# A change to a kernel

A Trainium2 kernel in Tile. Each change is traced through the code before it is run; then its result is given, and at the end why.

## The reference

~~~python
import math
import jax, jax.numpy as jnp
from jax import lax
import numpy as np
D_MODEL = 2048
BATCH = 1
SEQ = 256
DEPTH = 1
N_HEADS = 16
QK_NOPE_DIM = 128
ROPE_DIM = 64
V_HEAD_DIM = 128
Q_LORA_RANK = 512
KV_LORA_RANK = 512
MLA_WIDTH = N_HEADS * V_HEAD_DIM
CONV_WIDTH = D_MODEL
CONV_K = 3
ROPE_THETA = 10000.0
RMS_EPS = 1e-6
BLOCK_Q = 128
IN_SPLIT = [
    Q_LORA_RANK,
    KV_LORA_RANK,
    ROPE_DIM,
    MLA_WIDTH,
    CONV_WIDTH,
    CONV_WIDTH,
    CONV_WIDTH,
    CONV_WIDTH,
    D_MODEL,
    D_MODEL,
]
IN_TOTAL = sum(IN_SPLIT)
kernel_name = "hybrid_mla_shortconv_gated_merge"
def _rmsnorm(x, g):
    xf = x.astype(jnp.float32)
    r = lax.rsqrt(jnp.mean(xf * xf, axis=-1, keepdims=True) + RMS_EPS)
    return (xf * r * g.astype(jnp.float32)).astype(x.dtype)
def _rope_tables(positions):
    inv_freq = ROPE_THETA ** (-jnp.arange(0, ROPE_DIM, 2, dtype=jnp.float32) / ROPE_DIM)
    ang = positions.astype(jnp.float32)[..., None] * inv_freq
    return jnp.cos(ang), jnp.sin(ang)
def _apply_rope(x, cos, sin):
    xf = x.astype(jnp.float32)
    x1, x2 = jnp.split(xf, 2, axis=-1)
    out = jnp.concatenate([x1 * cos - x2 * sin, x1 * sin + x2 * cos], axis=-1)
    return out.astype(x.dtype)
def _causal_mla_attention(q_nope, q_rope, k_nope, k_rope, v):
    b, s, h, _ = q_nope.shape
    nb = s // BLOCK_Q
    scale = 1.0 / math.sqrt(QK_NOPE_DIM + ROPE_DIM)
    qn_blocks = q_nope.reshape(b, nb, BLOCK_Q, h, QK_NOPE_DIM).transpose(1, 0, 2, 3, 4)
    qr_blocks = q_rope.reshape(b, nb, BLOCK_Q, h, ROPE_DIM).transpose(1, 0, 2, 3, 4)
    key_pos = jnp.arange(s, dtype=jnp.int32)
    def one_block(args):
        qn, qr, blk = args
        sc = (jnp.einsum('bqhd,bkhd->bhqk', qn, k_nope)
              + jnp.einsum('bqhr,bkr->bhqk', qr, k_rope)).astype(jnp.float32) * scale
        q_pos = blk * BLOCK_Q + jnp.arange(BLOCK_Q, dtype=jnp.int32)
        mask = key_pos[None, :] <= q_pos[:, None]
        sc = jnp.where(mask[None, None], sc, -jnp.inf)
        p = jax.nn.softmax(sc, axis=-1).astype(v.dtype)
        return jnp.einsum('bhqk,bkhd->bqhd', p, v)
    out = lax.map(one_block, (qn_blocks, qr_blocks, jnp.arange(nb, dtype=jnp.int32)))
    return out.transpose(1, 0, 2, 3, 4).reshape(b, s, h, V_HEAD_DIM)
def setup_inputs(seed: int = 0) -> dict:
    key = jax.random.key(seed)
    ks = jax.random.split(key, 16)
    f32 = jnp.float32
    def w(k, shape, fan_in):
        return jax.random.normal(k, shape, f32) * (fan_in ** -0.5)
    def gain(k, n):
        return 1.0 + 0.02 * jax.random.normal(k, (n,), f32)
    x = jax.random.normal(ks[0], (BATCH, SEQ, D_MODEL), f32)
    start = jax.random.randint(ks[1], (BATCH, 1), 0, 1024, dtype=jnp.int32)
    positions = start + jnp.arange(SEQ, dtype=jnp.int32)[None, :]
    return {
        "x": x,
        "positions": positions,
        "pre_norm_g": gain(ks[2], D_MODEL),
        "w_in": w(ks[3], (D_MODEL, IN_TOTAL), D_MODEL),
        "q_a_norm_g": gain(ks[4], Q_LORA_RANK),
        "w_q_b": w(ks[5], (Q_LORA_RANK, N_HEADS * (QK_NOPE_DIM + ROPE_DIM)), Q_LORA_RANK),
        "kv_a_norm_g": gain(ks[6], KV_LORA_RANK),
        "w_kv_b": w(ks[7], (KV_LORA_RANK, N_HEADS * (QK_NOPE_DIM + V_HEAD_DIM)), KV_LORA_RANK),
        "conv_w": w(ks[8], (CONV_K, CONV_WIDTH), CONV_K),
        "w_o_mla": w(ks[9], (MLA_WIDTH, D_MODEL), MLA_WIDTH),
        "w_o_conv": w(ks[10], (CONV_WIDTH, D_MODEL), CONV_WIDTH),
        "w_out": w(ks[11], (D_MODEL, D_MODEL), D_MODEL),
        "post_norm_g": gain(ks[12], D_MODEL),
    }
def reference(x, positions, pre_norm_g, w_in, q_a_norm_g, w_q_b, kv_a_norm_g, w_kv_b,
              conv_w, w_o_mla, w_o_conv, w_out, post_norm_g):
    b, s, _ = x.shape
    cos, sin = _rope_tables(positions)
    for _layer in range(DEPTH):
        h = _rmsnorm(x, pre_norm_g)
        proj = jnp.einsum('bsd,de->bse', h, w_in)
        cuts = [int(c) for c in np.cumsum(IN_SPLIT)[:-1]]
        (q_a, c_kv, k_rope, z_mla, c_in, b_gate, c_gate, z_conv,
         g_mla, g_conv) = jnp.split(proj, cuts, axis=-1)
        q = jnp.einsum('bsr,re->bse', _rmsnorm(q_a, q_a_norm_g), w_q_b)
        q = q.reshape(b, s, N_HEADS, QK_NOPE_DIM + ROPE_DIM)
        q_nope, q_rope = q[..., :QK_NOPE_DIM], q[..., QK_NOPE_DIM:]
        kv = jnp.einsum('bsr,re->bse', _rmsnorm(c_kv, kv_a_norm_g), w_kv_b)
        kv = kv.reshape(b, s, N_HEADS, QK_NOPE_DIM + V_HEAD_DIM)
        k_nope, v = kv[..., :QK_NOPE_DIM], kv[..., QK_NOPE_DIM:]
        q_rope = _apply_rope(q_rope, cos[:, :, None, :], sin[:, :, None, :])
        k_rope = _apply_rope(k_rope, cos, sin)
        attn = _causal_mla_attention(q_nope, q_rope, k_nope, k_rope, v)
        attn = attn.reshape(b, s, MLA_WIDTH) * jax.nn.silu(z_mla)
        y_mla = jnp.einsum('bse,ed->bsd', attn, w_o_mla)
        u = c_gate * c_in
        u_pad = jnp.pad(u, ((0, 0), (CONV_K - 1, 0), (0, 0)))
        conv = sum(conv_w[k] * u_pad[:, k:k + s] for k in range(CONV_K))
        y_conv = jnp.einsum('bse,ed->bsd', b_gate * conv * jax.nn.silu(z_conv), w_o_conv)
        merged = jax.nn.sigmoid(g_mla) * y_mla + jax.nn.sigmoid(g_conv) * y_conv
        out = jnp.einsum('bsd,de->bse', merged, w_out)
        x = x + _rmsnorm(out, post_norm_g)
    return x
_drawn_inputs = setup_inputs
def setup_inputs(seed=0):
    import zlib
    import numpy as np
    out = dict(_drawn_inputs(seed))
    spreads = {}
    factors = {'q_a_norm_g': 8.0, 'kv_a_norm_g': 8.0, 'post_norm_g': 4.103}
    for name, (base, spread) in spreads.items():
        noise = np.random.default_rng([zlib.crc32(name.encode()), seed]).standard_normal(out[name].shape)
        drawn = base * np.exp(spread * noise) if base else spread * noise
        out[name] = __import__('jax').numpy.asarray(drawn.astype(out[name].dtype))
    for name, factor in factors.items():
        out[name] = (out[name] * factor).astype(out[name].dtype)
    return out
~~~

## The kernel

This version passes the check below. Parts that the changes do not touch are left out, as marked.

~~~python
import math
from contextlib import ExitStack
import numpy as np
import concourse.bass as bass
import concourse.tile as tile
from concourse import mybir
from concourse._compat import with_exitstack
from concourse.masks import make_causal_mask, make_identity
F32 = mybir.dt.float32
F32R = mybir.dt.float32r
I32 = mybir.dt.int32
AF = mybir.ActivationFunctionType
ALU = mybir.AluOpType
PSUM = bass.MemoryType.PSUM
P = 128
S = 256
NT = S // P
D = 2048
# ... lines 19 to 49 left out
def _parts_exact(bits, n):
# ... lines 51 to 53 left out
    for _ in range(n):
# ... lines 55 to 57 left out
        out.append(float(c))
# ... lines 59 to 65 left out
def tile_layer(ctx: ExitStack, tc: tile.TileContext, xw, w0, xb, x, pos, pvec, post_g, wc, wz, wcv, wkr, wqk, wqr, wv, cwr, wsq, xf, out):
# ... lines 67 to 79 left out
    dram = ctx.enter_context(tc.tile_pool(name="dram", bufs=1, space=bass.MemoryType.DRAM))
    plan = []
    def add(ap, width=UNIT):
        plan.append((ap, width))
# ... lines 84 to 89 left out
    for h in range(H):
        g, second = divmod(h, HG)
        if g + 1 < NG:
            made[h].append(("a" if second else "r", g + 1))
# ... lines 94 to 101 left out
    for i, j in order:
        if i == "z":
            u_gate[j // 4][j % 4] = add(wz[j // 4, j % 4])
        elif i in ("a", "r", "v"):
# ... lines 106 to 112 left out
    out_order = [(c, k) for c in range(2) for k in range(3)] + [(0, 3), (1, 3)]
    out_order += [(c, k) for c in (2, 3) for k in range(4)]
    u_out = {ck: add(wsq[4, ck[0], ck[1]]) for ck in out_order}
    raws, splits, early = {}, {}, {}
    done = {"raw": 0, "split": 0}
    def load_raw(i):
# ... lines 119 to 124 left out
        elif i in (1, 2):
# ... lines 126 to 135 left out
    def split_unit(i):
        t, w = raws.pop(i), plan[i][1]
        parts = []
        if i == u_kr:
            t = t[:, :w].rearrange("p (k c) -> p k c", k=KD)
            for h in range(2):
# ... lines 142 to 145 left out
                parts.append(both.rearrange("p k j c -> p k (j c)"))
# ... lines 147 to 157 left out
        for h in range(0, w, HALF):
            n = min(HALF, w - h)
            if u_out[3, 0] <= i < u_out[3, 3]:
                both = sraw.tile([P, 2, HALF], F32R, name=f"whl{i}_{h}", tag=SRAW[len(last_parts) % 3], bufs=2)
                last_parts.append(both)
# ... lines 163 to 167 left out
            parts.append((hi, lo))
# ... lines 169 to 179 left out
    def take(i):
        ahead(i)
        return pieces(splits.pop(i))
# ... lines 183 to 251 left out
    lat_f = {n: at_f[:, 4 * i : 4 * i + 4, :].rearrange("p (t k) s -> p t (k s)", t=NT) for i, n in enumerate(("qa", "ckv"))}
# ... lines 253 to 255 left out
    for i, area in enumerate((cv_f[:, :n, :], cv_f[:, n : 2 * n, :], at_f[:, H - n :, :])):
        early[u_qa[3 + i]] = area.rearrange("p k s -> p (k s)")
# ... lines 258 to 262 left out
    def turned(src, via, n, far=None, queue=nc.gpsimd):
# ... lines 264 to 266 left out
        if far is None:
            far = dram.tile([P, P * n], F32, name="far", tag=f"far{n}", bufs=4)[:, :]
# ... lines 269 to 280 left out
    def split_scaled(dst, src, k):
        if k < 3:
            a = nc.vector.tensor_scalar(dst[:, k, :S], src, col("pre_g", k), None, op0=ALU.mult)
# ... lines 284 to 286 left out
        tc.keep_in_program_order(
            nc.vector.scalar_tensor_tensor(
                dst[:, k, S:], src, col("pre_g", k), dst[:, k, :S].bitcast(F32), op0=ALU.mult, op1=ALU.subtract
            )
        )
    def squares(name, chunks):
        ss = temp(f"ss_{name}", (P, NT), tag="rms_s")
        for t, (src, junk) in enumerate(chunks):
# ... lines 295 to 302 left out
    def input_norm():
        ss = squares("x", [(x_tok[:, t, :], x_tok[:, t, :]) for t in range(NT)])
        v = temp("v_x", (P, NT), tag="rms_v")
        nc.vector.tensor_scalar(v[:, :], ss[:, :], 1.0 / D, EPS, op0=ALU.mult, op1=ALU.add)
        inverse_root(r_col[:, :], v[:, :])
        nc.vector.tensor_tensor(r_sq[:, :], r_col[:, :], r_col[:, :], op=ALU.mult)
# ... lines 309 to 311 left out
        far = dram.tile([NT, S // NT], F32, name="far_r")
# ... lines 313 to 324 left out
    def rows(dst):
        tc.keep_in_program_order(nc.vector.tensor_tensor(dst, dst, r_x[:, :], op=ALU.mult))
    tables_pi = temp("ta_i", (P, SQ), I32, 1)
    def tables():
# ... lines 329 to 335 left out
        scale(r[:, :], y[:, :], col("freq"), None, op0=ALU.mult)
        def less(r, n, c):
            scale(y[:, :], n[:, :], c, None, op0=ALU.mult)
# ... lines 339 to 341 left out
        scale(y[:, :], r[:, :], inv, None, op0=ALU.mult)
# ... lines 343 to 347 left out
        scale(n1[:, :], r[:, :], inv, small, op0=ALU.mult, op1=ALU.add)
# ... lines 349 to 351 left out
        yield
        lim = float(np.nextafter(np.float32(math.pi), np.float32(0)))
        tc.keep_in_program_order(nc.vector.tensor_scalar(r[:, :], r[:, :], lim, -lim, op0=ALU.min, op1=ALU.max))
        nc.vector.scalar_tensor_tensor(y[:, :], r[:, :], -1.0, r[:, :], op0=ALU.mult, op1=ALU.max)
        tc.keep_in_program_order(nc.scalar.activation(n2[:, :], r[:, :], AF.Sin))
        tc.keep_in_program_order(nc.scalar.activation(n1[:, :], y[:, :], AF.Sin, bias=hpi[:, :], scale=-1.0))
        yield
# ... lines 359 to 361 left out
        for dst, src in ((cos_t, n1), (sin_t, n2)):
# ... lines 363 to 366 left out
            else:
                tc.keep_in_program_order(
                    nc.gpsimd.tensor_scalar(dst[32:64, :], dst[quarter, :], -1.0, None, op0=ALU.mult)
                )
            copied(dst[64:, :], dst[half, :])
        yield
    def rope(src, dst, keep=False):
        a, b = temp("rp_a", bufs=1), temp("rp_b", bufs=1)
        first = nc.vector.tensor_tensor(a[:, :], src, cos_t[:, :], op=ALU.mult)
        if keep:
            tc.keep_in_program_order(first)
        for q in range(4):
            i, o = slice(32 * q, 32 * q + 32), slice(32 * (q ^ 1), 32 * (q ^ 1) + 32)
            nc.vector.tensor_tensor(b[o, :], src[i, :], sin_t[i, :], op=ALU.mult)
        nc.vector.tensor_tensor(dst, a[:, :], b[:, :], op=ALU.add)
    def latent_products(pss, k, w, wk):
        cols = [x_both[:, k, o : o + P] for o in (0, P, S, S + P)]
        wh, wl_ = w(wk, R)
        for i, ws, first, last in ((0, wh, True, False), (2, wh, False, False), (0, wl_, False, True)):
            for t in range(NT):
                matmul(
                    pss[t][:, :], cols[i + t], ws, start=first and k == 0, stop=last and k == KD - 1
                )
    def latent_norm(name, pss, then=None):
        f = lat_f[name]
        ss = squares(name, [(pss[t][:, :], f[:, t, :]) for t in range(NT)])
        v, r = temp(f"v_{name}", (P, NT), tag="rms_v"), temp(f"r_{name}", (P, NT), tag="rms_r")
        nc.vector.scalar_tensor_tensor(v[:, :], ss[:, :], 1.0 / R, r_sq[:, :], op0=ALU.mult, op1=ALU.mult)
# ... lines 395 to 398 left out
        nc.vector.tensor_tensor(r[:, :], r[:, :], r_col[:, :], op=ALU.mult)
        far = dram.tile([P, NT * R], F32, name=f"far_{name}")
        for t in range(NT):
            nc.scalar.activation(f[:, t, :], pss[t][:, :], AF.Copy, scale=r[:, t : t + 1])
# ... lines 403 to 407 left out
    def latent_split(name, both, g):
        f = lat_f[name].rearrange("p t (i k x) -> p k t i x", i=4, k=KR)
        for k in range(KR):
            hi, lo = (both[:, k, o : o + S].rearrange("p (t i x) -> p t i x", t=NT, i=4) for o in (0, S))
            tc.keep_in_program_order(nc.scalar.activation(hi, f[:, k], AF.Copy, scale=col(g, k)))
            tc.keep_in_program_order(
                nc.vector.scalar_tensor_tensor(lo, f[:, k], col(g, k), hi.bitcast(F32), op0=ALU.mult, op1=ALU.subtract)
# ... lines 415 to 417 left out
    for i in range(KD // 2):
# ... lines 419 to 421 left out
        w = take(u_qa[i])
# ... lines 423 to 425 left out
    for i in range(4):
        w = take(u_ckv[i])
# ... lines 428 to 454 left out
    def narrow(names, w, j, src, **kw):
        pss = [bank(n, **kw) for n in names]
        blocks = [
            (ps, w((j + i) * KR + k, P), src[:, k, :], k == 0, k == KR - 1)
            for i, ps in enumerate(pss) for k in range(KR)
        ]
        first_parts(blocks)
        def rest():
            second_parts(blocks)
            for ps in pss:
                f = temp("f")
                whole(f[:, :], ps)
                yield f
        return rest
    def group_a(g, together=False):
        w = take(u_grp["a", g])
# ... lines 471 to 473 left out
        yield
# ... lines 475 to 479 left out
        for j, f in enumerate(fs):
            split_act(qn[0][:, j, :], qn[1][:, j, :], f[:, :])
        for j, f in enumerate((k or keys())()):
            split_act(kn[:, 0, j, :], kn[:, 1, j, :], f[:, :])
        groups["a", g] = qn, kn
    def group_r(g):
        kw = {} if g else {"tag": "cv", "bufs": 2}
        rest = narrow([f"qr{g}"], take(u_grp["r", g]), 0, qa, **kw)
        yield
# ... lines 489 to 495 left out
    def group_v(v):
        vv = pair("vv", (P, NT, HV * DV))
        w = take(u_grp["v", v])
# ... lines 499 to 505 left out
        yield
# ... lines 507 to 527 left out
    def softmax(h, sc, wide_sc, behind):
# ... lines 529 to 545 left out
        nc.vector.tensor_scalar(nb[:, :], mx[:, :], -SCALE, None, op0=ALU.mult)
# ... lines 547 to 553 left out
        for t in range(NT):
            o = slice(t * P, (2 * t + 1) * P)
            nc.vector.tensor_scalar(p[:, o], p[:, o], rs[:, t : t + 1], None, op0=ALU.mult)
# ... lines 557 to 564 left out
    def values(h, pt):
# ... lines 566 to 572 left out
        yield
# ... lines 574 to 579 left out
        nc.vector.tensor_tensor(at, f[:, :].rearrange("p (t i x) -> p t i x", t=NT, i=4), at, op=ALU.mult)
        if j == HV - 1:
            g = h // HV
            tc.keep_in_program_order(
                nc.gpsimd.dma_start(out=far_at[g][:, :], in_=at_f[:, 4 * g : 4 * g + 4, :].rearrange("p k s -> p (k s)"))
            )
    at_t = at_f[:, :, :].rearrange("p (v t k) s -> p v t (k s)", v=NV, t=NT)
    far_at, far_cv, far_m = (
        [dram.tile([P, NT * 512], F32, name=f"far_{n}{g}") for g in range(4)] for n in ("at", "cv", "m")
    )
    z_ps = {}
    def quarter(pss, w, i):
        for t in range(NT):
            for k4 in range(4):
                k = 4 * i + k4
                a = [x_both[:, k, o + t * P : o + (t + 1) * P] for o in (0, S)]
                product(pss[t][:, :], a, w(k4, 512), k == 0, k == KD - 1)
    def gates(v, i):
        if i == 0:
            z_ps["now"] = [bank(f"z{v}_{t}") for t in range(NT)]
        quarter(z_ps["now"], take(u_gate[v][i]), i)
    def gates_done(v):
        for t in range(NT):
            ps, g, r = z_ps["now"][t], at_t[:, v, t, :], r_col[:, t : t + 1]
            nc.scalar.activation(g, ps[:, :], AF.Sigmoid, scale=r)
            now = nc.vector.scalar_tensor_tensor(g, ps[:, :], r, g, op0=ALU.mult, op1=ALU.mult)
# ... lines 606 to 614 left out
    def channels(h, i):
        if i == 0:
            cv_ps["now"] = [bank(f"cv{h}_{t}", tag="cv", bufs=2) for t in range(NT)]
        quarter(cv_ps["now"], take(u_head[h][i]), i)
        if i == 3:
            channels_done(*divmod(h, 4))
    def channels_done(j, n):
        for t in range(NT):
# ... lines 623 to 625 left out
                nc.scalar.activation(u, ps[:, :], AF.Copy, scale=r)
            elif n == 1:
                nc.vector.scalar_tensor_tensor(u, ps[:, :], r, u, op0=ALU.mult, op1=ALU.mult)
            elif n == 2:
                nc.scalar.activation(w, ps[:, :], AF.Copy, scale=r)
            else:
                g = temp("cg", (P, 512), bufs=1)
                nc.scalar.activation(g[:, :], ps[:, :], AF.Sigmoid, scale=r)
                nc.vector.scalar_tensor_tensor(g[:, :], ps[:, :], r, g[:, :], op0=ALU.mult, op1=ALU.mult)
                nc.vector.tensor_tensor(w, w, g[:, :], op=ALU.mult)
    def channels_join(j, t):
        u, w = cv_t[:, j, t, :], cv_w[:, t, :]
        nc.vector.tensor_tensor(u, u, w, op=ALU.mult)
        via = temp("cw", (P, 512), bufs=2) if t else temp("mv2", (P, 512), bufs=1, tag="mv2x")
        go, _ = turned(u, via, 4, far_cv[j][:, 512 * t : 512 * (t + 1)])
        go()
        return lambda: None
    def taps(j, t):
        u, parts = cv_t[:, j, t, :], []
        def bring(dst, src):
            tc.keep_in_program_order(nc.gpsimd.dma_start(out=dst, in_=src))
        for d in (1, 2):
            m = temp(f"mv{d}", (P, 512), bufs=1, tag=f"mv{d}x")
            if t:
                bring(m[:d, :], cv_t[P - d :, j, 0, :])
            else:
                tc.keep_in_program_order(nc.gpsimd.memset(m[:d, :], 0.0))
            bring(m[d:, :], u[: P - d, :])
            parts.append(m[:, :])
        def tap(d):
            cw = temp("cw", (P, 512), bufs=2)
            bring(cw[:, :], cwr[2 - d : 3 - d, 512 * j : 512 * (j + 1)].to_broadcast([P, 512]))
            return cw
        def join(dst, a, b, op):
            tc.keep_in_program_order(nc.vector.tensor_tensor(dst, a, b, op=op))
        cws = [tap(d) for d in (1, 2)]
        yield
        for a, cw in zip(parts, cws):
            join(a, a, cw[:, :], ALU.mult)
        join(parts[0], parts[0], parts[1], ALU.add)
        cw = tap(0)
        yield
        join(u, u, cw[:, :], ALU.mult)
        join(u, u, parts[0], ALU.add)
        yield
# ... lines 671 to 683 stand in the diff
                    x = area[:, i, k, :]
                    nc.vector.scalar_tensor_tensor(
                        x, x, col("pre_g", KH * i + kq * c + k), r_x[:, :], op0=ALU.mult, op1=ALU.mult
                    )
                yield
            a11, a21 = area[:, 0, :, :P], area[:, 0, :, P:]
            a12, a22 = area[:, 1, :, :P], area[:, 1, :, P:]
            u, w, f7, f3 = (
                cv_f[:, 8 + 2 * i : 10 + 2 * i, :].rearrange("p a (b s) -> p (a b) s", b=2) for i in range(4)
            )
            def tt(o, a, b, op):
                nc.vector.tensor_tensor(o, a, b, op=op)
            def part(n, src, sign=1.0):
                f = early_pool.tile([P, kq, 2, P], F32R, name=f"form{n}_{c}", tag="form", bufs=2)
                hi, lo = f[:, :, 0, :], f[:, :, 1, :]
                nc.scalar.activation(hi, src, AF.Copy, scale=sign)
                if sign == 1.0:
                    nc.vector.tensor_tensor(lo, src, hi.bitcast(F32), op=ALU.subtract)
                else:
                    nc.vector.scalar_tensor_tensor(lo, src, sign, hi.bitcast(F32), op0=ALU.mult, op1=ALU.subtract)
# ... lines 704 to 710 stand in the diff
            for n, src, sign, s in (
                ("11", a11, 1.0, None), ("22", a22, 1.0, None), ("12", a12, 1.0, None), ("5", u, 1.0, (u, a22, a21, ALU.subtract)),
                ("6", w, -1.0, (w, u, a11, ALU.add)), ("7", f7, 1.0, (f7, a11, a21, ALU.subtract)),
                ("3", f3, 1.0, (f3, w, a12, ALU.subtract)),
            ):
                if s:
                    tt(*s)
                go = part(n, src, sign)
                yield
                go()
        while True:
            yield
    form_steps = make_forms()
    tap, coming, ps_by_head = None, [], {}
    def arrive():
        coming.pop(0)()
    def score(h, later=False):
        made_here = scores(h)
        def rest():
            ps_by_head[h], come = made_here(later)
            coming.append(come)
        return rest if later else rest()
    for h in range(H):
        v, at = divmod(h, HV)
        if at == 0:
            for i in range(4):
                gates(v, i)
                if v == 0 and i == 0:
                    ckv_come()
                elif v == 0 and i == 1:
                    key_rope()
                elif v == 0 and i == 2:
                    latent_split("qa", qa, "q_g")
                elif v and i == 0:
                    arrive()
                elif v and i == 1:
                    pt = turn(ps_by_head.pop(h - 1))
                    next(tap)
                elif v and i == 2:
                    o = values(h - 1, pt)
                    next(o)
                    finish_all(make("v", v))
                    score(h)
                    finish_all(o)
            if v:
                next(tap)
            else:
                latent_split("ckv", ckv, "kv_g")
            gates_done(v)
            if v:
                arrive()
        if h == 0:
            ahead(u_grp["r", 0])
            for i in first:
                finish_all(make(*i))
        if at == 2:
            score(h)
        channels(h, 0)
        if h == 0:
            score(h)
        if at in (1, 3) and h < H - 1:
            arrive()
        if at == 0:
            coming.append(gates_turn(v, 0))
        channels(h, 1)
        if at == 0:
            arrive()
            coming.append(gates_turn(v, 1))
        else:
            pt = turn(ps_by_head.pop(h - 1))
        if h == H - 2:
            score(h + 1)
        if at == 2 or h == H - 1:
            next(tap)
        if at == 2:
            arrive()
# ... lines 787 to 795 stand in the diff
            steps.append(values(h - 1, pt))
        for g in steps:
            next(g)
        if not at:
            arrive()
            if v:
                coming.append(channels_join(v - 1, 0))
        ahead_by_one = at in (0, 2) and h < H - 2
        if ahead_by_one:
            rest = score(h + 1, later=True)
        finish_all(*steps[::-1])
        if h == H - 1:
            pt = turn(ps_by_head.pop(h))
        channels(h, 3)
        if ahead_by_one:
            rest()
        if at == 2 or h == H - 1:
            next(tap)
        while len(coming) > ahead_by_one and h < H - 1:
            arrive()
        if h == H - 1:
            finish_all(values(h, pt))
        if at == 3:
            coming.append(channels_join(v, 1))
        if at == 1:
            tap = taps(v, 1)
            next(tap)
        elif at == 3 and h + 1 < H or h == H - 2:
            tap = taps(v, 0)
            next(tap)
    coming.append(channels_join(3, 0))
    while coming:
        arrive()
    bstack.close()
    fstack.close()
    estack.close()
    right = ctx.enter_context(ExitStack())
    wides = right.enter_context(tc.tile_pool(name="wides", bufs=1, side="right", reuse_waits="tile"))
    sraw = right.enter_context(tc.tile_pool(name="sraw", bufs=1, side="right", reuse_waits="tile"))
    gstack = ExitStack()
    forms = gstack.enter_context(tc.tile_pool(name="forms", bufs=1, side="right", reuse_waits="tile"))
    SRAW = ("rt", "rb", "rc")
    last_parts = []
    def sum_tile(name, tag):
        return sraw.tile([P, UNIT], F32, name=name, tag=tag, bufs=2)
    def wide(name, tag, bufs=1):
        return wides.tile([P, 512], F32, name=name, tag=tag, bufs=bufs)
    kept = {}
    def keep(key, t):
        kept[key] = dram.tile([P, 512], F32, name="kept_" + "_".join(map(str, key)))
        queue = nc.gpsimd if key[0] == "m" else nc.scalar
        tc.keep_in_program_order(queue.dma_start(out=kept[key][:, :], in_=t[:, :]))
# ... lines 848 to 855 stand in the diff
    def plain(i, pss, both, kk, after=None):
        def load():
            if done["raw"] <= i:
                load_raw(i)
                done["raw"] += 1
        def split():
            if done["split"] <= i:
                split_unit(i)
                done["split"] += 1
            return pieces(splits.pop(i))
        def mm(w):
            if kk == 0:
                pss.extend(bank(f"sq{i}_{t}") for t in range(NT))
            for t in range(NT):
                for k4 in range(4):
                    a = [both(4 * kk + k4)[:, o + t * P : o + (t + 1) * P] for o in (0, S)]
                    product(pss[t][:, :], a, w(k4, 512), kk == 0 and k4 == 0, kk == 3 and k4 == 3)
        unit(load, split, mm, after)
    def block(c, n, both, afters, last):
        pss = []
        out = []
        for kk in range(4):
            plain(u_d[c][n][kk], pss, both, kk, (lambda: last(pss)) if kk == 3 else afters.get(kk))
            out.append(seq.pop())
        return out
    def turned_unit(far, both, first, queue=nc.sync):
        box = []
        def load():
            t = wpool.tile([P, UNIT], F32, name=f"turned{len(seq)}_{first}", tag="raw", bufs=3)
            for i, f in enumerate(far):
                queue.dma_start(out=t[:, i * 1024 : (i + 1) * 1024], in_=f[:, :])
            box.append(t)
        def split():
            for i in range(len(far)):
                for t in range(NT):
                    o = i * 1024 + t * 512
                    split_turned(box[0][:, o : o + 512], both[first + i], t)
        return [load, split, None, None]
    def split_turned(src, both, t):
        ts, lo = slice(t * P, (t + 1) * P), slice(t * P + S, (t + 1) * P + S)
        split_act(quarters(both[:, :, ts]), quarters(both[:, :, lo]), by_rows(src, 4))
    def gate_block(c, n, key, afters):
        def last(pss):
            for t in range(NT):
                g = wide(f"sg{n}_{c}_{t}", "abcd"[2 * n + t])
                nc.scalar.activation(g[:, :], pss[t][:, :], AF.Sigmoid, scale=r_col[:, t : t + 1])
                keep((key, c, t), g)
            if 3 in afters:
                afters[3]()
        return block(c, n, lambda k: x_both[:, k, :], afters, last)
    def branch_block(c, both):
        y = []
        def early():
            for t in range(NT):
                y.append(wide(f"y{c}_{t}", "y", 2))
                again(("gm", c, t), y[t])
        def last(pss):
            if c == 3:
                for t in range(NT):
                    y.append(wide(f"y{c}_{t}", "y", 2))
                    nc.scalar.activation(y[t][:, :], pss[t][:, :], AF.Copy)
                    keep(("y", c, t), y[t])
                return
            early()
            for t in range(NT):
# ... lines 921 to 926 stand in the diff
            g, m = (
                wide(f"v{n}{c}_{t}", "y", 2) if c < 2 else late.tile([P, 512], F32, name=f"v{n}{c}_{t}")
                for n in "gm"
# ... lines 930 to 948 stand in the diff
                go()
        return block(c, 3, lambda k: both[k // 4][:, k % 4, :], {1: soon}, last)
    def paired(c):
        banks, raw, res = {}, {}, {}
        def load(n, k, tag):
            def go():
                t = sum_tile(f"b{c}_{n}_{k}", tag)
                nc.sync.dma_start(out=t[:, :], in_=wsq[n, c, k])
                raw[n, k] = t
            return go
        def split(name, src, plus):
            def go():
                t = raw[src]
                if plus and name[:2] != "V7":
                    nc.vector.tensor_tensor(t[:, :], t[:, :], raw[plus][:, :], op=ALU.add)
                if name[:2] == "V5":
                    k = plus[1]
                    tc.keep_in_program_order(
                        nc.gpsimd.dma_start(out=raw[1, k][:, :], in_=wsq[1, c, 2 + k], accum_op=ALU.add)
                    )
                out = []
                for h in range(2):
                    hi = wpool.tile([P, HALF], F32R, name=f"shi{c}_{name}_{h}", tag="whi", bufs=5)
                    lo = wpool.tile([P, HALF], F32R, name=f"slo{c}_{name}_{h}", tag="wlo", bufs=5)
                    split_act(hi[:, :], lo[:, :], t[:, h * HALF : (h + 1) * HALF])
                    out.append((hi, lo))
                return pieces(out)
            return go
        def mm(b, f, u, first, last):
            tag, bufs = {"X": ("cv", 2), "Z": ("st", 1), "Y": ("o", 1)}[b]
            def go(w):
                if first and u == 0:
                    banks[b] = bank(f"s{b}{c}", tag=tag, bufs=bufs)
                for k4 in range(4):
                    k = 4 * u + k4
                    a = (form[f][:, k, 0, :], form[f][:, k, 1, :])
                    more = {} if first else {"skip_group_check": True}
                    product(banks[b][:, :], a, w(k4, 512), first and k == 0, k == KH - 1, **more)
            return go
        def copy(name, b):
            res[name] = wide(f"s{name}{c}", name)
            nc.scalar.activation(res[name][:, :], banks[b][:, :], AF.Copy)
        def plus(name, b):
            nc.vector.tensor_tensor(res[name][:, :], res[name][:, :], banks[b][:, :], op=ALU.add)
        def gate(name, key, t, sign, src=None):
# ... lines 994 to 1004 left out
            plus("b", "Z")
            gate("b", "gc", 0, -1.0)
        def done_y():
            plus("a", "Y")
            gate("a", "gm", 0, 1.0)
        items = [
            ("Q1", (0, 0), "rt", None, "11", "X", True, False, lambda: copy("a", "X")),
            ("V5", (0, 0), None, (1, 0), "5", "Z", True, False, None),
            ("V6", (0, 0), None, (1, 2), "6", "X", False, False, lambda: copy("b", "X")),
            ("V7", (1, 0), None, (1, 2), "7", "X", False, False, done_c),
            ("V4", (0, 0), None, (0, 2), "22", "X", False, True, done_x),
            ("V3", (1, 2), None, None, "3", "Z", False, True, done_z),
            ("Q2", (0, 2), None, None, "12", "Y", True, True, done_y),
        ]
        loads = {"Q1": ((0, 0), "rt"), "V5": ((1, 0), "rb"), "V6": ((1, 2), "rc"), "V4": ((0, 2), "rb")}
        out = {}
        for name, (n, k), _, p, f, b, first, last, after in items:
            us = []
            for u in range(2):
                ld = None
                if name in loads:
                    (ln, lk), tag = loads[name]
                    ld = load(ln, lk + u, tag)
                us.append([
                    ld, split(f"{name}{u}", (n, k + u), p and (p[0], p[1] + u)), mm(b, f, u, first, last),
                    after if u else None,
                ])
            out[name] = us
        return out
    def interleave(s, after):
        for name in ("Q1", "V5", "V6", "V7", "V4", "V3", "Q2"):
            seq.extend(s[name])
            seq.extend(after.get(name, []))
    bothp = {}
    def both_tiles(n):
        if not bothp:
            xstack.close()
            bothp["pool"] = main.enter_context(tc.tile_pool(name="bothp", bufs=1, reuse_waits="tile"))
        return [bothp["pool"].tile([P, 4, 2 * S], F32R, name=f"{n}_both{i}", tag=f"both{i}", bufs=1) for i in range(4)]
    class Late(list):
        def __init__(self, n):
            self.n = n
        def __getitem__(self, i):
            if not len(self):
                self.extend(both_tiles(self.n))
            return list.__getitem__(self, i)
# ... lines 1051 to 1058 stand in the diff
    s1, s2, s3 = (paired(c) for c in (1, 2, 3))
# ... lines 1060 to 1075 stand in the diff
    def merged_tiles():
        gstack.close()
        nonlocal late
        m_pool["pool"] = right.enter_context(tc.tile_pool(name="merged_pool", bufs=1, side="right", reuse_waits="tile"))
        late = lstack.enter_context(tc.tile_pool(name="late", bufs=1, side="right", reuse_waits="tile"))
        m_b.extend(m_pool["pool"].tile([P, 4, 2 * S], F32R, name=f"m_both{i}") for i in range(4))
    def m_unit(c):
        u = turned_unit(far_m[c : c + 1], m_b, c, nc.gpsimd)
        def after(v):
            old = v[3]
            v[3] = lambda: (old and old(), u[0]())
        return after, u[1]
    b2, b3 = v[2:]
    old_last = s3["Q2"][1][3]
    s3["Q2"][1][3] = lambda: (old_last(), merged_tiles())
    for c, (v, at) in enumerate(((v[1][0], v[1][2]), (b2[0], b2[2]), (b3[0], b3[3]))):
        load_after, m_split = m_unit(c)
        load_after(v)
        old = at[3]
        at[3] = lambda old=old, m_split=m_split: (m_split(), old and old())
    seq.extend(b2 + b3)
    nl = ns = 0
    ready = {}
    for j in range(len(seq)):
        ahead_loads = 0
        while nl < len(seq):
            if nl > j and seq[nl][0]:
                pass
            if sum(1 for q in seq[j + 1 : nl + 1] if q[0]) > 4:
                break
            if seq[nl][0]:
                seq[nl][0]()
            nl += 1
        if nl == len(seq):
            left = sum(1 for q in seq[j + 1 :] if q[0])
            while left + done["raw"] - u_out[0, 0] < 3:
                load_raw(done["raw"])
                done["raw"] += 1
        while ns < min(j + 3, len(seq)):
            ready[ns] = seq[ns][1]()
            ns += 1
        if j + 3 > len(seq) and done["split"] == u_out[0, 0]:
            split_unit(done["split"])
            done["split"] += 1
        w = ready.pop(j)
        if seq[j][2]:
            seq[j][2](w)
        if seq[j][3]:
            seq[j][3]()
    last_m = turned_unit(far_m[3:4], m_b, 3, nc.gpsimd)
    def out_product(ps, t, w, kk):
        ts = slice(t * P, (t + 1) * P)
        for k4 in range(4):
            k = 4 * kk + k4
            m = m_b[kk]
            product(ps[:, :], (m[:, k4, ts], m[:, k4, t * P + S : (t + 1) * P + S]), w(k4, 512), k == 0, k == KD - 1)
    def out_products(pss, w, kk):
        for t in range(NT):
            out_product(pss[t], t, w, kk)
    pss = [[bank(f"out{c}_{t}") for t in range(NT)] for c in range(2)]
    for i, (c, kk) in enumerate(out_order[:3]):
# ... lines 1137 to 1144 stand in the diff
    op = ctx.enter_context(tc.tile_pool(name="op", bufs=1))
    xr = op.tile([P, NT, D], F32, name="xr")
    og = op.tile([P, NT, D], F32, name="og")
    gb = op.tile([P, D], F32, name="gb")
    nc.scalar.dma_start(out=gb[:, :], in_=post_g.to_broadcast([P, D]))
    nc.scalar.dma_start(out=xr[:, :, :], in_=x)
    def out_block(c, t, ps):
        cs = slice(512 * c, 512 * c + 512)
        junk = op.tile([P, 512], F32, name=f"junk{c}_{t}", tag="junk", bufs=2)
        nc.scalar.activation(junk[:, :], ps[:, :], AF.Square, accum_out=ssq[:, t, c : c + 1])
        if c == 3 and t:
            return ps
        og_now = nc.vector.tensor_tensor(og[:, t, cs], ps[:, :], gb[:, cs], op=ALU.mult)
        if c == 3:
            tc.keep_in_program_order(og_now)
    last = []
    def row_norm(t):
        ss, rr = row_s[t], row_r[t]
        nc.scalar.activation(ss[:, :], ssq[:, t, 3:4], AF.Sqrt, scale=1.0 / D, bias=part[:, t : t + 1])
        tc.keep_in_program_order(nc.vector.reciprocal(rr[:, :], ss[:, :]))
        return rr
    def normed(t, a, b, rr):
        cs = slice(a, b)
        r = nc.vector.scalar_tensor_tensor(
            og[:, t, cs], og[:, t, cs], rr[:, 0:1], xr[:, t, cs], op0=ALU.mult, op1=ALU.add
        )
        tc.keep_in_program_order(r)
    def store(t, a, b, src):
        tc.keep_in_program_order(nc.sync.dma_start(out=out[t * P : (t + 1) * P, a:b], in_=src))
    def finish(t):
        rr = row_norm(t)
        for a, b in ((0, 256), (256, 512), (512, 1024), (1024, 1536), (1536, 2048)):
            normed(t, a, b, rr)
            store(t, a, b, og[:, t, a:b])
    def finish_by_two(t, ps):
        fins = [bank(f"fin{i}", tag=tag, bufs=1)[:, :S] for i, tag in enumerate(("st", "o"))]
        cuts = [(512 + S * i, 512 + S * (i + 1)) for i in range(2)]
        for fin, (a, b) in zip(fins, cuts):
            matmul(fin, ident[:, :], xr[:, t, a:b], start=True, stop=False)
        rr = row_norm(t)
        dg = op.tile([P, P], F32, name="dg")
        tc.keep_in_program_order(nc.scalar.activation(dg[:, :], ident[:, :], AF.Copy, scale=rr[:, 0:1]))
        o = op.tile([P, 512], F32, name="o_fin")
        for i, (fin, (a, b)) in enumerate(zip(fins, cuts)):
            matmul(fin, dg[:, :], og[:, t, a:b], start=False, stop=True)
            tc.keep_in_program_order(nc.scalar.activation(o[:, S * i : S * (i + 1)], fin, AF.Copy))
        for a, b in ((0, 256), (256, 512), (1024, 1536)):
            normed(t, a, b, rr)
            store(t, a, b, og[:, t, a:b])
        cs = slice(1536, 2048)
        tc.keep_in_program_order(nc.vector.tensor_tensor(og[:, t, cs], ps[:, :], gb[:, cs], op=ALU.mult))
# ... lines 1196 to 1203 stand in the diff
        for kk in range(4) if c == 2 else (3,):
            out_products(pss[c], take(u_out[c, kk]), kk)
        for t in range(NT):
            out_block(c, t, pss[c][t])
    nc.vector.reduce_sum(part[:, :], ssq[:, :, :3], axis=mybir.AxisListType.X)
    nc.vector.tensor_scalar(part[:, :], part[:, :], 1.0 / D, EPS, op0=ALU.mult, op1=ALU.add)
    pss = [bank(f"out3_{t}") for t in range(NT)]
    for t in range(NT):
        for kk in range(4):
            if t == 0:
                last.append(take(u_out[3, kk]))
            out_product(pss[t], t, last[kk], kk)
        ps = out_block(3, t, pss[t])
        finish_by_two(t, ps) if t else finish(t)
def _cols(w):
    k, n = w.shape
    return np.ascontiguousarray(
        w.reshape(k // P, P, n // P, P).transpose(2, 1, 0, 3)
    ).reshape(n // P, P, k)
def _feat(v):
    return v.reshape(-1, P).T
def kernel(x, positions, pre_norm_g, w_in, q_a_norm_g, w_q_b, kv_a_norm_g, w_kv_b,
           conv_w, w_o_mla, w_o_conv, w_out, post_norm_g):
    import concourse.bacc as bacc
    from concourse.bass_utils import run_bass_kernel_spmd
    arr = lambda a: np.asarray(a)
    x, w_in, w_q_b, w_kv_b = arr(x), arr(w_in), arr(w_q_b), arr(w_kv_b)
    conv_w, w_o_mla, w_o_conv, w_out = arr(conv_w), arr(w_o_mla), arr(w_o_conv), arr(w_out)
    x2 = x.reshape(S, D)
    sizes = [R, R, DR, D, D, D, D, D, D, D]
    cuts = np.cumsum([0] + sizes)
    q_a, c_kv, k_r, z, c_in, b_g, c_g, z_c, g_m, g_c = (
        w_in[:, a:b] for a, b in zip(cuts[:-1], cuts[1:])
    )
    wq = w_q_b.reshape(R, H, DN + DR)
    wkv = w_kv_b.reshape(R, H, DN + DV)
    def grouped(w):
        w = _cols(np.ascontiguousarray(w).reshape(R, -1)).reshape(NG, -1, P, R)
        return np.ascontiguousarray(w.transpose(0, 2, 1, 3)).reshape(NG, P, -1)
    wv = np.ascontiguousarray(wkv[:, :, DN:]).reshape(KR, P, NV, HV * DV)
    wv = np.ascontiguousarray(wv.transpose(2, 1, 0, 3)).reshape(NV, P, -1)
    wqk = np.concatenate([grouped(wq[:, :, :DN]), grouped(wkv[:, :, :DN])], axis=2)
    freq = (10000.0 ** (-np.arange(0, DR, 2) / DR)).astype(np.float32)
    pv = np.zeros((P, PV_N), np.float32)
    cols = {
        "pre_g": _feat(arr(pre_norm_g)), "q_g": _feat(arr(q_a_norm_g)), "kv_g": _feat(arr(kv_a_norm_g)),
# ... lines 1250 to 1255 left out
    arrays = {
# ... lines 1257 to 1278 left out
        "xf": xt.reshape(2, KD // 2, P, S).transpose(0, 2, 1, 3).reshape(2, P, UNIT),
# ... lines 1280 to 1282 left out
    for name, a in arrays.items():
        ins[f"{name}_dram"] = a
        args.append(
            nc.dram_tensor(f"{name}_dram", a.shape, mybir.dt.from_np(a.dtype), kind="ExternalInput").ap()
        )
    args.append(nc.dram_tensor("out_dram", (S, D), F32, kind="ExternalOutput").ap())
# ... lines 1289 to 1292 left out
~~~

## The check

Each version is built for the chip and then run in the instruction-level simulator with its race detector on. The run must end, and the outputs must be finite and agree with the reference within bounds. A version can fail by a data race, a semaphore race, a deadlock, NaN or inf, wrong values, a read of memory that it has not written, or a refusal by the build. The simulator fills memory that was never written with NaN and refuses most reads of bytes that still belong to an earlier tile. Tile gives a tile its slot at its first write; tiles of one tag take their slots in the order in which the code first writes them, while other ready work may be reordered; a deadlock over slots is found when the kernel is built.

## Change 1, to the kernel above

~~~diff
--- before.py
+++ after.py
@@ -671,13 +671,16 @@
     cv_w = bp.tile([P, NT, 512], F32, name="cv_w")
     KH = KD // 2
     FORMS = ("11", "5", "6", "7", "22", "3", "12")
-    far_form = {n: dram.tile([P, KH * 2 * P], F32R, name=f"far_form{n}") for n in FORMS}
+    far_form = {n: dram.tile([P, KH * 2 * P], F32, name=f"far_form{n}") for n in FORMS}
     def make_forms():
         kq = KH // 2
         for c in range(2):
             area = at_f[:, 8:, :].rearrange("p (i k) s -> p i k s", i=2)
             for i in range(2):
-                nc.sync.dma_start(out=area[:, i], in_=xf[i][:, c * kq * S : (c + 1) * kq * S].rearrange("p (k s) -> p k s", k=kq))
+                tc.keep_in_program_order(
+                    nc.sync.dma_start(out=area[:, i], in_=xf[i][:, c * kq * S : (c + 1) * kq * S].rearrange("p (k s) -> p k s", k=kq))
+                )
+            yield
             yield
             for i in range(2):
                 for k in range(kq):
@@ -704,7 +707,7 @@
                 w = kq * 2 * P
                 return lambda: tc.keep_in_program_order(
                     nc.gpsimd.dma_start(
-                        out=far_form[n][:, c * w : (c + 1) * w], in_=f[:, :, :, :].rearrange("p k j c -> p (k j c)")
+                        out=far_form[n][:, c * w : (c + 1) * w], in_=f[:, :, :, :].rearrange("p k j c -> p (k j c)").bitcast(F32)
                     )
                 )
             goes = []
@@ -787,9 +790,8 @@
         if 0 < h < 8:
             next(form_steps)
         channels(h, 2)
-        if 0 < h < 8:
+        if h < 8:
             next(form_steps)
-        if 0 < h < 8:
             next(form_steps)
         steps = [make(*i, *([at == 3] if i[0] == "a" else [])) for i in made[h]]
         if at:
@@ -848,8 +850,10 @@
     def again(key, t):
         tc.keep_in_program_order(nc.gpsimd.dma_start(out=t[:, :], in_=kept[key][:, :]))
     form = {n: forms.tile([P, KH, 2, P], F32R, name=f"form_{n}") for n in FORMS}
-    for n in FORMS:
-        nc.gpsimd.dma_start(out=form[n][:, :, :, :].rearrange("p k j c -> p (k j c)"), in_=far_form[n][:, :])
+    def bring_form(n):
+        nc.sync.dma_start(
+            out=form[n][:, :, :, :].rearrange("p k j c -> p (k j c)").bitcast(F32), in_=far_form[n][:, :]
+        )
     seq = []
     def unit(load=None, split=None, mm=None, after=None):
         seq.append([load, split, mm, after])
@@ -921,6 +925,7 @@
                 nc.vector.tensor_tensor(y[t][:, :], pss[t][:, :], y[t][:, :], op=ALU.mult)
                 keep(("m", c, t), y[t])
         return block(c, 2, lambda k: both[k // 4][:, k % 4, :], {}, last)
+    fetches = []
     def merged_block(c, both):
         got = []
         def fetch(t):
@@ -930,19 +935,26 @@
             )
             again(("gc", c, t), g)
             again(("y" if c == 3 else "m", c, t), m)
+            q = None
             if c == 3:
                 q = late.tile([P, 512], F32, name=f"vq{t}")
                 again(("gm", c, t), q)
-                nc.vector.tensor_tensor(m[:, :], m[:, :], q[:, :], op=ALU.mult)
-            got.append((g, m))
+            got.append((g, m, q))
         def soon():
-            for t in range(1 if c < 2 else NT):
-                fetch(t)
+            if c < 2:
+                fetch(0)
+            elif c == 2:
+                for f in fetches[2:]:
+                    for t in range(NT):
+                        f(t)
+        fetches.append(fetch)
         def last(pss):
             for t in range(NT):
                 if len(got) <= t:
                     fetch(t)
-                g, m = got[t]
+                g, m, q = got[t]
+                if q:
+                    nc.vector.tensor_tensor(m[:, :], m[:, :], q[:, :], op=ALU.mult)
                 nc.vector.tensor_tensor(g[:, :], pss[t][:, :], g[:, :], op=ALU.mult)
                 nc.vector.tensor_tensor(m[:, :], m[:, :], g[:, :], op=ALU.add)
                 go, _ = turned(m[:, :], g[:, :], 4, far_m[c][:, 512 * t : 512 * (t + 1)])
@@ -1051,8 +1063,8 @@
     make_identity(nc, ident[:, :])
     seq.extend(gate_block(0, 0, "gm", {}))
     at_b, cv_b = Late("at"), Late("cv")
-    at_u = [turned_unit(far_at[2 * i : 2 * i + 2], at_b, 2 * i) for i in range(2)]
-    cv_u = [turned_unit(far_cv[2 * i : 2 * i + 2], cv_b, 2 * i) for i in range(2)]
+    at_u = [turned_unit(far_at[i : i + 1], at_b, i) for i in range(4)]
+    cv_u = [turned_unit(far_cv[i : i + 1], cv_b, i) for i in range(4)]
     g0 = gate_block(0, 1, "gc", {})
     p = [branch_block(c, at_b) for c in range(4)]
     v = [merged_block(c, cv_b) for c in range(4)]
@@ -1060,16 +1072,25 @@
     gate_last, branch_last = s2["Q2"][1][3], p[2][3][3]
     p[2][3][3] = None
     s2["Q2"][1][3] = lambda: (gate_last(), branch_last())
+    seq.extend(g0)
+    def with_form(u, n):
+        old = u[0]
+        u[0] = lambda: (old(), bring_form(n))
+    with_form(seq[4], "11")
+    with_form(seq[6], "5")
+    for name, n in (("Q1", "6"), ("V5", "7"), ("V6", "22"), ("V4", "3")):
+        with_form(s1[name][1], n)
+    with_form(p[1][0], "12")
     interleave(s1, {
-        "Q1": g0[:1], "V5": g0[1:2], "V6": g0[2:3], "V7": g0[3:] + at_u[:1], "V4": at_u[1:] + p[0][:2],
-        "V3": p[0][2:], "Q2": p[1][:3],
+        "Q1": at_u[:1] + p[0][:1], "V5": at_u[1:2] + p[0][1:2], "V6": at_u[2:3] + p[0][2:3], "V7": at_u[3:] + p[0][3:],
+        "V4": p[1][:2], "V3": p[1][2:3], "Q2": p[1][3:],
     })
     interleave(s2, {
-        "Q1": p[1][3:], "V5": p[2][:1], "V6": p[2][1:2], "V7": p[2][2:3], "V4": p[2][3:], "Q2": p[3][:1],
+        "Q1": p[2][:1], "V5": p[2][1:2], "V6": p[2][2:3], "V7": p[2][3:], "V4": p[3][:2], "Q2": p[3][2:3],
     })
     interleave(s3, {
-        "Q1": p[3][1:2], "V5": p[3][2:3], "V6": p[3][3:] + cv_u[:1], "V7": cv_u[1:] + v[0][:1], "V4": v[0][1:3],
-        "V3": v[0][3:], "Q2": v[1],
+        "Q1": p[3][3:] + cv_u[:1], "V5": cv_u[1:2] + v[0][:1], "V6": cv_u[2:3] + v[0][1:2], "V7": cv_u[3:] + v[0][2:3],
+        "V4": v[0][3:] + v[1][:1], "V3": v[1][1:2], "Q2": v[1][2:],
     })
     m_b = Late("m")
     m_pool, late, lstack = {}, None, ExitStack()
@@ -1137,8 +1158,6 @@
         w = take(u_out[c, kk])
         if i == 0:
             last_m[0]()
-        if i == 2:
-            last_m[1]()
         out_products(pss[c], w, kk)
     lstack.close()
     main.close()
@@ -1196,8 +1215,11 @@
         store(t, 512, 1024, o[:, :])
         normed(t, 1536, 2048, rr)
         store(t, 1536, 2048, og[:, t, cs])
-    for c, kk in out_order[3:6]:
-        out_products(pss[c], take(u_out[c, kk]), kk)
+    for i, (c, kk) in enumerate(out_order[3:6]):
+        w = take(u_out[c, kk])
+        if i == 1:
+            last_m[1]()
+        out_products(pss[c], w, kk)
     for c in range(3):
         if c == 2:
             pss.append([bank(f"out{c}_{t}") for t in range(NT)])
~~~

### Trace

1. Hunks in order.
 - `far_form` becomes F32; the `xf` loads into `area` are kept in order, with one more `yield`.
 - The store of `f` is bitcast to F32.
 - `form_steps` also advances at h = 0.
 - The seven form loads become `bring_form(n)` on `nc.sync`.
 - `merged_block`: `q` is kept in `got`, and `soon` for c == 2 fetches for c = 2 and 3.
 - `at_u`, `cv_u`: four units of one `far` each.
 - `g0` enters `seq` first, `with_form` attaches the form loads, and the interleaving is new.
 - `last_m[1]` moves to the second out loop, past `main.close()`.

2. Generator count. Per c: 2 yields after the load, one per i (2), one per form (7), so 11, or 22 in all. Calls: h = 0 gives 2, h = 1..7 give 3 each, so 23. Call 23 runs the last `go()` of form "3" at c = 1. Every column of `far_form` is therefore written by h = 7.

3. Does the h = 0 load hit live bytes? `area` is `at_f[:, 8:, :]`. One `early` area ends there too (u_qa[5]); its split is traced in the qa phase, before h = 0. `lat_f` uses chunks 0..7. Gates write chunks 8.. only at v = 2, h = 8. In `make_forms`, `r_x` is first read by the third call, at h = 1, the head where it was first read there before. The scratch `cv_f[:, 8:16]` is needed by channels at j = 2, also h = 8. Nothing overlaps untracked.

4. Dtypes. The store is F32 to F32 on gpsimd. `bring_form` is F32 to F32 on sync. The Trainium skill's DMA page says a float32r destination always casts and a cast needs the gpsimd path; the bitcast on both sides makes this a plain copy, legal on sync. The bits were already rounded by `part`, so values do not change. Whether the builder objects to an F32 DMA feeding a float32r matmul is not shown by any printed line.

5. Is each form present before its matmul? `seq` holds units 0..3 of gate 0 and 4..7 of `g0`. "11" comes with load 4 and "5" with load 6. "6" comes with Q1's second load, "7" with V5's, "22" with V6's, "3" with V4's, "12" with `p[1][0]`. Uses are Q1, V5, V6, V7, V4, V3, Q2. `p[1][0]` follows V4 and precedes Q2. All four named s1 units have a load in `loads`, so `old()` is callable. Each load is traced ahead of its matmul.

6. Order of the plain units. `load_raw` counts upward, so the relative order must stay g0, p0..p3, v0..v3. s1 carries p0[0..3], p1[0..3]. s2 carries p2[0..3], p3[0..2]. s3 carries p3[3], v0[0..3], v1[0..3]. Then come b2, b3. The order is unchanged and nothing is dropped.

7. `xstack.close()` runs in the first split of `at_u[0]`, now index 10 (8 and 9 are Q1). Splits run while `ns < j + 3`, so index 10 is split at j = 8. The last reader of `x_both` is unit 7 of g0, traced at j = 7, its callback included. The close comes one step after it: exact, but sufficient.

8. `at_both` before use: `at_u[0]` precedes p0[0], `at_u[1]` p0[1], `at_u[2]` p0[2], `at_u[3]` p0[3]. The cv side holds likewise for v0. Could `cv_u[0]`, split before the matmul of p3[3] is traced, overwrite a live tile? It writes `both0`, last read by p3[0]; p3[3] reads `both3`, which `cv_u[3]` rewrites much later. That closes it.

9. PSUM. `p[2][3][3]` is deferred to s2's Q2, while p3[0] now runs under V4. Both hold default-tag banks: 2 + 2 = 4. `out0` and `out1` take four default banks accumulating together in the passing code, so four slots exist. v0[0] comes at s3's V5, after p2's banks are read. X, Z and Y use "cv", "st" and "o".

10. Kept keys. p1[3] needs ("gm", 1, t): it sits after s1's V4 and Q2, whose `done_x` and `done_y` store t = 1 and t = 0. p2's callback follows `gate_last`. The c == 3 fetch reads ("gm", 3), ("gc", 3) and ("y", 3), stored by the end of s3's Q2 and p3[3]; it runs at b2[1]. `late` was opened by `merged_tiles` at s3's Q2. The c = 1 `soon` in V3 uses the "y" tag, not `late`. All ten `late` tiles existed before, so no growth. `q` multiplies `m` in `last` before the add, giving the same product.

11. m units. `m_split` for c = 0 hangs on v1[2], which follows Q2's second unit, so `m_b` exists. Its load at v1[0] reads `far_m[0]`, stored after v0[3], an earlier unit. That raw tile comes behind v1_1, v1_2, v1_3 and b2_0 on three slots, so it waits for a split traced later, at Q2's first unit. Is there a cycle? That split needs its own sync load and hi/lo slots freed by earlier matmuls; V3 and Q2 matmuls need no result of the waiting DMA. No cycle appears in the printed lines.

12. Sum tiles: V4's `rb` load waits for V7's split. V7's split needs tiles loaded earlier, V5's accumulate and hi/lo slots freed by earlier matmuls, so it progresses.

13. `last_m[1]` after `main.close()`: is its tile in a closed pool? It is a `wpool` "raw" tile. `take` keeps loading and splitting after the close, which points to `wpool` outliving `main`; its opening is left out. `m_b` is in `right`. It writes `m_b[3]`, first read by kk = 3 in the later loop over c. The raw tile is held over two more takes. Slots come from a free pool and two remain to circulate, so a later load need not wait for it; the depth of `ahead` is left out.

14. Forecast: no fault found. The riskiest access is the split of `at_u[0]` closing `xstack` one step after g0, covered by `while ns < min(j + 3, len(seq))`. Residual risk is the long-held raw tile of step 13 and a builder rule on float32r inputs. A pass is expected.

Verdict before the run: it passes the check (chance of passing: 72 in 100).

### Result

The version passed the check. It also gave the right result on a Trainium2 chip.

## Why change 1 passed

A near version produced NaN or inf:

~~~text
NonfiniteError: far_form6_642 has 131072 nan elements, 50%
~~~

From that version to this one:

~~~diff
--- before.py
+++ after.py
@@ -683,5 +683,4 @@
             yield
             yield
-            yield
             for i in range(2):
                 for k in range(kq):
@@ -794,5 +793,4 @@
         if h < 8:
             next(form_steps)
-        if 0 < h < 8:
             next(form_steps)
         steps = [make(*i, *([at == 3] if i[0] == "a" else [])) for i in made[h]]
~~~

The generator runs only as far as it is called, and nothing checks that it reached its last form. That is where the change could most easily have broken.

In this version each `c` yields 2 + 2 + 7 = 11 times, so 22 in all. The calls are 2 at `h = 0` and 3 at each of `h = 1..7`, so 23. Call 23 resumes after the last yield and runs the final `go()`, for form "3" at `c = 1`. The pair of `next(form_steps)` under `if h < 8:` together with the two yields keeps this right, with no call to spare.

The near version has one more yield per `c` (24) and guards the last call with `0 < h < 8` (22 calls). At `c = 1` its yields 18 to 24 belong to "11", "22", "12", "5", "6", "7", "3". Call 22 stops at the yield after `part` for "6", before its `go()`. The second half of "6", and of "7" and "3", never reaches DRAM.

`far_form["6"]` holds 128 × 2048 = 262144 elements, and half is the message's 131072, 50%. It is named because `bring_form` takes "11", "5", "6" in that order and "6" is the first incomplete one.

The counts come from the code. That memory that was never written is filled with NaN is the simulator's rule. The near version on a chip: not run.

The trace in hindsight. The forecast was right. Step 2 decided it: 22 yields against 23 calls, with the last call running the `go()` of "3" at `c = 1`. Step 5 added that each form is brought before its use. 

The result settles the doubt in step 4, an F32 load feeding float32r operands, and the slot doubts in steps 11 and 13. Step 13 rested on left-out lines for the opening of `wpool` and the depth of `ahead`, and step 9 inferred the default bank count from the passing code.

To carry over. When yields or `next` calls of a hand-stepped generator change, count both and confirm that one call resumes after the last yield if a write follows it, then check that every block its readers fetch has been written.
